# A change to a kernel

A Trainium2 kernel in raw Bass. Each change is traced through the code before it is run; then its result is given, and at the end why.

## The inputs

From the reference program:

~~~python
D_MODEL = 1024
BATCH = 1
SEQ = 512
DEPTH = 1
GRID_W = 64
PLE_DIM = 256
ATT_HEADS = 8
ATT_KV_HEADS = 2
HEAD_DIM = 128
Q_BLOCK = 128
ROPE_THETA = 10000.0
DN_HEADS = 8
DN_DK = 128
DN_DV = 128
CONV_K = 5
CHUNK = 64
EPS = 1e-6
ATT_W = ATT_HEADS * HEAD_DIM
KV_W = ATT_KV_HEADS * HEAD_DIM
DN_KW = DN_HEADS * DN_DK
DN_VW = DN_HEADS * DN_DV
IN_SIZES = (ATT_W, KV_W, KV_W, ATT_W,
            DN_KW, DN_KW, DN_VW, 2 * DN_HEADS, 2 * DN_HEADS, DN_VW,
            D_MODEL, D_MODEL)
IN_W = ATT_W + 2 * KV_W + ATT_W + 2 * DN_KW + DN_VW + 4 * DN_HEADS + DN_VW + 2 * D_MODEL
CTX_LEN = 256
GLA_HEADS = 4
GLA_DK = 64
GLA_DV = 128
GLA_WIDTH = GLA_HEADS * GLA_DV
GATE_RANK = 16
GATE_NORMALIZER = 16.0
POOL_WINDOWS = (2, 4, 8, 16)
POOL_GROUP = 128
POOL_WIDTH = POOL_GROUP * len(POOL_WINDOWS)
MIX_WIDTH = GLA_WIDTH + POOL_WIDTH
Q_COLS = GLA_HEADS * GLA_DK
K_COLS = GLA_HEADS * GLA_DK
V_COLS = GLA_WIDTH
G_COLS = GLA_WIDTH
A_COLS = 2 * GATE_RANK
OFF_K = Q_COLS
def setup_inputs(seed=0):
    out = dict(first_inputs(seed))
    for name, value in second_inputs(seed + 1).items():
        if name != "x":
            out[name + "_2"] = value
    return out
def setup_inputs(seed=0):
    import zlib
    import numpy as np
    out = dict(_drawn_inputs(seed))
    spreads = {}
    factors = {'q_norm': 7.639,
     'k_norm': 8.0,
     'ple_norm': 3.0,
     'norm1_g_2': 3.633,
     'b_decay_2': 3.991,
     'gla_norm_g_2': 23.201,
     'pool_scale_2': 15.747,
     'dn_norm': 5.037,
     'norm_post': 3.817,
     'norm2_g_2': 8.0}
    for name, (base, spread) in spreads.items():
        noise = np.random.default_rng([zlib.crc32(name.encode()), seed]).standard_normal(out[name].shape)
        drawn = base * np.exp(spread * noise) if base else spread * noise
        out[name] = __import__('jax').numpy.asarray(drawn.astype(out[name].dtype))
    for name, factor in factors.items():
        out[name] = (out[name] * factor).astype(out[name].dtype)
    return out
~~~

## The kernel

This version passes the check below. Parts that the changes do not touch are left out, as marked.

~~~python
import itertools
from contextlib import ExitStack
import numpy as np
import concourse.bass as bass
from concourse import mybir
F32 = mybir.dt.float32
U32 = mybir.dt.uint32
ALU = mybir.AluOpType
ACT = mybir.ActivationFunctionType
AXX = mybir.AxisListType.X
P = 128
SEQ, DM = 512, 1024
NT = SEQ // P
KC = DM // P
# ... lines 15 to 21 left out
CTX = 256
NTC = CTX // P
# ... lines 24 to 30 left out
ROUNDS = SEQ // CAP
NOWHERE = 4 * SEQ
NP = 16
RING = 3
O_AQ, O_AK, O_AV, O_AZ = 0, 1024, 1280, 1536
O_DQ, O_DB, O_DZ, O_GA, O_GD = 2560, 5632, 5664, 6688, 7712
O2_Q, O2_K, O2_V, O2_G, O2_A, O2_P = 0, 256, 512, 1024, 1536, 1568
WC = 256
CK = 64
NCK = SEQ // CK
C_ID, C_ONE, C_EPS = 0, 128, 256
C_SEL = C_EPS + 4
C_HEAD = C_SEL + 32
# ... lines 44 to 53 left out
C_N = C_PAIR + 4
# ... lines 55 to 106 left out
def weight_order():
    blocks, slot_group = [], []
    def stream(key, name, col, n):
# ... lines 110 to 120 stand in the diff
        stream(("bra", b), "w_br_att", b * WC, WC)
    slot_group.append((len(blocks), 4))
# ... lines 123 to 170 left out
        self.i, self.per, self.at = None, {}, None
# ... lines 172 to 176 left out
    def did(self, ins, sem=None, also=()):
        sem = self.chain if sem is None else sem
        ins.then_inc(sem, 1)
        self.raised[sem] = self.raised.get(sem, 0) + 1
        self.eng.wait_ge(sem, self.value(self.raised, sem))
        for s in also:
            self.raise_(s)
# ... lines 184 to 190 left out
    def need(self, sem, n=1):
        self.followed[sem] = self.followed.get(sem, 0) + n
        self.eng.wait_ge(sem, self.value(self.followed, sem))
# ... lines 194 to 202 left out
        self.at = (dict(self.raised), dict(self.followed))
# ... lines 204 to 206 left out
        for table, before in ((self.raised, self.at[0]), (self.followed, self.at[1])):
# ... lines 208 to 212 left out
def build(nc, a, out, dumps):
    ctx = ExitStack()
    with ctx:
        def sb(name, *shape):
            return ctx.enter_context(nc.sbuf_tensor(name, [P, *shape], F32))
        def sem(name):
            return ctx.enter_context(nc.semaphore(name))
        const = sb("const", C_N)
# ... lines 221 to 231 left out
        spare = const[:, C_EPS + 3:C_EPS + 4]
# ... lines 233 to 240 left out
        ss = small[:, 0:64]
# ... lines 242 to 249 left out
        gpar = sb("gpar", 3, 16)
        arow = sb("arow", 2, WC)
        wrt = sb("wrt", KC, NG + NE)
# ... lines 253 to 258 stand in the diff
        def at(off, *shape):
            n = int(np.prod(shape))
            assert off + n <= ARENA, (off, n)
            top[0] = off + n
            v = arena[:, off:off + n]
            if len(shape) == 1:
                return v
            names = "abcde"[:len(shape)]
            return v.rearrange(f"p ({' '.join(names)}) -> p {' '.join(names)}",
                               **{k: s for k, s in zip(names[1:], shape[1:])})
        K = 256
        hT = at(0, KC, SEQ)
        mixT = at(16 * K, KC, SEQ)
        B = 32 * K
# ... lines 273 to 275 left out
        oT = at(B, KC, SEQ)
# ... lines 277 to 280 left out
        azs = at(B + 106 * K, KC, SEQ)
# ... lines 282 to 292 left out
        jA = at(top[0], DM)
# ... lines 294 to 300 stand in the diff
        part_a = [at(B + 40 * K + 2 * n * SEQ, 4, WC) for n in range(3)]
# ... lines 302 to 380 left out
        la_at = top[0] = top[0] + DM
# ... lines 382 to 385 left out
        kst_at = top[0]
# ... lines 387 to 392 left out
        swork = at(top[0], 2, 2, 2, P)
# ... lines 394 to 400 stand in the diff
        part_c = [at(147 * K, 4, WC), at(151 * K, 4, WC), at(115 * K, 4, WC)]
# ... lines 402 to 405 left out
        STATES = (4, 5, 0, 3, 1, 2)
# ... lines 407 to 418 stand in the diff
        rgrp = at(top[0], 3, NT, NG)
# ... lines 420 to 448 left out
        index = at(top[0], ROUNDS * NP + 4).bitcast(U32)
        y_index = at(top[0], ROUNDS * NP).bitcast(U32)
        icol = at(top[0], 2).bitcast(U32)
        ycol = at(top[0], 2).bitcast(U32)
# ... lines 453 to 464 left out
        row_k = at(top[0], ROUNDS * NP)
# ... lines 466 to 475 stand in the diff
        mask = arow.rearrange("p a n -> p (a n)").rearrange("p (t x n) -> p t x n", t=NT, x=2)
# ... lines 477 to 488 left out
        y_dram = scratch("y_dram", 2 * SEQ + 1, DM)
        x3_dram = scratch("x3_dram", SEQ, DM)
        gs_dram = scratch("gs_dram", 2, DM)
# ... lines 492 to 498 stand in the diff
            x1_ready x1T_ready x2_ready mod_ready h2_ready hc_ready mT_ready
            k2_ready a2_ready absz_ready lz_ready la_ready bexp_ready qb_ready kexp_ready kst_ready
            sprev_ready sc_ready o2_ready sq2_ready rt2_ready cat_ready x3_raw x3_ready h3_ready lg_ready
# ... lines 502 to 513 left out
        for k in range(2):
            s["ld_pm", k] = sem(f"ld_pm{k}")
# ... lines 516 to 528 left out
        wo23_src = [a["w_blocks"][n_wide + b].rearrange("p (c n) -> p c n", n=WC) for b in range(2)]
        slot_of, before, turn_of, last = [], [], [], {}
# ... lines 531 to 546 left out
        wout_src = a["w_expert_out_2"][0].rearrange("(i x) (p c) n -> i x p c n", x=2, p=P)
# ... lines 548 to 550 left out
        freed_in = [4 if n < RING else 2 if n < 10 else 1 for n in range(NP)]
        freed_by = list(itertools.accumulate(freed_in))
        FREED = freed_by[-1]
# ... lines 554 to 560 stand in the diff
# ... lines 561 to 566 left out
        steps = []
        DEPTH, LATER = 4, 9
        for i in range(NH * NT + LATER - NT + 1):
            if i < NH * NT:
# ... lines 571 to 608 stand in the diff
            return [at_key[what, b], at_key[what, b + 1]]
        def seven_bank(u, k):
            return psv[:, (SEVEN_JOB[u] + k) % 4, :].rearrange("p (j n) -> p j n", j=2)
# ... lines 612 to 642 left out
        def spread(v, n=P):
            return v.unsqueeze(2).broadcast_to([P, v.shape[1], n])
        def over(v, m):
# ... lines 646 to 653 stand in the diff
# ... lines 654 to 687 left out
        products_by = {}
        stage_products = {}
        def await_stage(eng, n):
            eng.wait_ge(s["phase"], 3 * n)
            for r, many in stage_products[n].items():
                eng.wait_ge(s["full_" + r], many)
        block = ctx.enter_context(nc.Block())
        @block.tensor
        def _(pe):
            L = Lane(pe, None)
            jobs = {"v": 0, "s": 0}
# ... lines 699 to 707 left out
            def slot(key):
                n = at_slot[0]
                assert weights[n][0] == key, (weights[n][0], key)
                at_slot[0] += 1
                pe.wait_ge(s["ld_w", slot_of[n]], 16 * turn_of[n])
                return slot_view(n)
            def used(r, *keys):
                for key in keys:
                    products_by["block", at_key[key]] = r, jobs[r]
# ... lines 717 to 727 left out
            def feature_tile(r, w, j, src, kc=KC, n=SEQ):
                o = bank(r)
                product(o[:, 0:n], [(w[:, c, j * P:(j + 1) * P], src[:, c, :]) for c in range(kc)])\
                    .then_inc(s["full_" + r], 1)
# ... lines 732 to 735 left out
            def seven(u, x, part, term, first=False, by_token=False, lower=lambda: None, w=None):
# ... lines 737 to 786 left out
            def turn_chunks(v):
# ... lines 788 to 791 left out
                m.then_inc(s["full_s"], 1)
# ... lines 793 to 795 left out
            ada = [0, 0]
            def ada_rows():
                w = [slot(("ada", ada[0] + n)) for n in range(2)]
                o = bank("s")
                for c in range(KC):
                    for n in range(2):
                        k = 64 * n + 32 * (c % 2)
                        m = mm(o[k:k + 32, 0:WC], csilu[:, c, :], w[n][:, c, :], start=(c < 2), stop=(c >= KC - 2))
                m.then_inc(s["full_s"], 1)
                used("s", ("ada", ada[0]), ("ada", ada[0] + 1))
                ada[0] += 2
            def ada_turn():
                L.need(s["row_ready"])
                o = bank("s")
                for j in range(2):
                    m = mm(o[:, 4 * j:4 * j + 4], arow[:, ada[1] % 2, j * P:(j + 1) * P], fold_pair, start=True,
                           stop=True)
                m.then_inc(s["full_s"], 1)
                ada[1] += 1
# ... lines 815 to 821 left out
            m.then_inc(s["full_s"], 1)
# ... lines 823 to 826 left out
            m.then_inc(s["full_s"], 1)
# ... lines 828 to 834 left out
            L.need(s["hT_ready"])
# ... lines 836 to 845 stand in the diff
            def turn_heads(t):
# ... lines 847 to 869 stand in the diff
                if what == "scores":
                    mm(bank("s"), qkT[:, h, t * P:(t + 1) * P], qkT[:, NH + h // (NH // NKV), :], start=True,
                       stop=True).then_inc(s["full_s"], 1)
# ... lines 873 to 877 left out
                elif what == "ada_turn":
                    ada_turn()
                elif what == "head":
                    L.need(s["pT_ready"], NT)
# ... lines 882 to 887 stand in the diff
            for u in range(U_BRA, U_DZ):
                seven(u, oT, part_a, term_o)
# ... lines 890 to 904 left out
            def off_first(n):
# ... lines 906 to 914 left out
                m.then_inc(s["full_s"], 1)
            def off_second(n):
# ... lines 917 to 923 left out
                m.then_inc(s["full_s"], 1)
# ... lines 925 to 1111 left out
            def decay_rests(t):
# ... lines 1113 to 1116 left out
                m.then_inc(s["full_s"], 1)
            def pool(g):
                pe.wait_ge(s["ld_pm", g % 2], 16 * (g // 2 + 1))
# ... lines 1120 to 1126 left out
            def pool_out(g):
                L.need(s["mT_ready"])
                mm(bank("s"), wpool[:, g, :], pmTs[:, g, :], start=True, stop=True).then_inc(s["full_s"], 1)
# ... lines 1130 to 1132 left out
            pe.wait_ge(s["corner_ready"], N_CORNER[U_QP])
            pe.wait_ge(s["raw_ready"], 3 * U_QP + 2)
            for j in range(2):
                turn("s", [q2tok[:, t, j * P:(j + 1) * P] for t in range(NT)])
            pe.wait_ge(s["raw_ready"], 3 * (U_QP + 1))
# ... lines 1138 to 1148 left out
            def gate_row(c0):
# ... lines 1150 to 1153 left out
                m.then_inc(s["full_s"], 1)
            L.need(s["k2_ready"])
            for n in range(12):
                if n in (0, 4, 6):
# ... lines 1158 to 1163 stand in the diff
                    pe.wait_ge(s["ld_wrt"], 32)
                    o = bank("s")
                    product(o[:, 0:NG + NE], [(mod[:, 24 + c, 0:1].broadcast_to([P, P]), wrt[:, c, :])
                                              for c in range(KC)]).then_inc(s["full_s"], 1)
# ... lines 1168 to 1190 left out
            for m2 in range(2):
# ... lines 1192 to 1203 left out
                for hh in range(2):
# ... lines 1205 to 1211 stand in the diff
                for c in range(KC):
# ... lines 1213 to 1221 left out
            o = bank("s")
# ... lines 1223 to 1228 stand in the diff
                    mm(first[b][:, 0:WC], catT[:, c, 0:P], wo2[b][:, c, :], start=(c == 4), stop=False)
                if b == 1:
                    L.need(s["o2_ready"])
                    assert jobs["s"] == S_NORM, jobs["s"]
                    for h in range(H2):
                        hq = slice(h * 32, (h + 1) * 32)
                        mm(bank("s"), fold[hq, 0:1].broadcast_to([32, P]), rr[hq, :], start=True, stop=True)\
                            .then_inc(s["full_s"], 1)
# ... lines 1237 to 1324 left out
            with pe.Fori(0, rounds) as r:
# ... lines 1326 to 1336 left out
                def turn_pair(n):
                    k = n % 2
                    pe.wait_ge(s[f"xg_k{k}"], r * (HALF * 16) + 16 * (n // 2 + 1))
# ... lines 1340 to 1359 left out
                def second(n, before):
                    k = n % 2
# ... lines 1362 to 1368 stand in the diff
                first(0, None, lambda: turn_pair(1))
# ... lines 1370 to 1407 left out
        def _(sp):
            issued = [0]
            def load(dst, src, name):
                sp.dma_start(dst, src).then_inc(s[name], 16)
# ... lines 1412 to 1422 left out
            def load_win(n, x, part=0, parts=1):
                k = n % RING
                c = slice(part * KC // parts, (part + 1) * KC // parts)
                sp.dma_start(win[2 * k + x][:, c, :], win_src[n, x][:, c, :]).then_inc(s["ld_win", k], 16)
# ... lines 1427 to 1431 left out
                        sp.dma_start(win[2 * k + x][:, c, :], win_src[n, x][:, c, :]).then_inc(signal, 16)
# ... lines 1433 to 1440 stand in the diff
                sp.dma_start(x3_dram[t * P:(t + 1) * P, :], x3[:, t, :]).then_inc(s["ld_tile", t], 16)
            def third_pair(t):
                sp.wait_ge(s["ld_tile", t], 48)
                sp.wait_ge(s["half_ready"], 2 * NT + NTC + t + 1)
# ... lines 1445 to 1461 left out
            await_stage(sp, 3)
# ... lines 1463 to 1475 left out
            await_stage(sp, 4)
# ... lines 1477 to 1482 left out
            for g in range(2):
                sp.dma_start(pm[:, g, :, :], a["c_pool"][:, g, :, :]).then_inc(s["ld_pm", g], 16)
            sp.wait_ge(s["zeroed"], 3)
            for q in range(4):
                for d in range(2):
                    load(wdec[32 * q + RANK * d:32 * q + RANK * (d + 1), d * 256:(d + 1) * 256],
# ... lines 1489 to 1494 stand in the diff
            sp.dma_start(pms[2], a["c_pool"][:, 2, :, :]).then_inc(s["ld_pm", 0], 16)
            sp.wait_ge(s["ld_gs"], 32)
# ... lines 1497 to 1510 stand in the diff
            r, many = products_by["block", len(weights) - 1]
# ... lines 1512 to 1533 stand in the diff
            rounds = rounds_of(sp)
            with sp.Fori(0, rounds) as r:
                def next_win(n):
                    for part in range(pieces[n]):
                        sp.wait_ge(s["win_used"], r * FREED + (freed_by[n - RING] - pieces[n] + 1 + part))
                        if n == NP - 1:
                            load_win_halves(n)
                        else:
# ... lines 1542 to 1550 stand in the diff
                    next_win(n)
                    next_wout(n - 1, n - RING)
                next_wout(NP - 3, NP - 2 - RING)
                next_win(NP - 2)
                next_wout(NP - 2, NP - 1 - RING)
# ... lines 1556 to 1563 stand in the diff
# ... lines 1564 to 1566 left out
                        sp.wait_ge(s["wout_used"], r * NP + used)
                        for x in range(2):
                            sp.dma_start(wout[2 * k + x], wout_src[k, x]).then_inc(s["ld_wout", k], 16)
# ... lines 1570 to 1575 stand in the diff
                sp.wait_ge(s[f"st_y{k}"], rounds * (NP // 2 * 16) + 16 * (1 - k))
# ... lines 1577 to 1582 left out
            for n, t in enumerate(END):
                sp.wait_ge(s["out_ready"], n + 1)
                sp.dma_start(out[0, t * P:(t + 1) * P, :], x3[:, t, :]).then_inc(s["ld_out"], 16)
# ... lines 1586 to 1589 left out
        def _(act):
# ... lines 1591 to 1597 left out
            def evict(dst, n, sig, func=ACT.Copy, **kw):
                b = full()
                src = b[:, 0:n]
                if len(dst.shape) == 3:
                    src = src.rearrange("p (a b) -> p a b", b=dst.shape[2])
                L.did(A(dst, src, func, **kw), s[sig] if sig else None, [s["free_s"]])
# ... lines 1604 to 1606 left out
            ada = [0, 0]
            def ada_rows():
                b = full()
                if not ada[0]:
                    act.wait_ge(s["rows_saved"], 16)
                L.did(A(arow[:, ada[0] % 2, :], b[:, 0:WC], ACT.Copy), s["row_ready"], [s["free_s"]])
                ada[0] += 1
            def ada_turn():
                n = 4 * ada[1]
                b = full()
                L.did(A(mod[:, n:n + 4, :].rearrange("p (w j) n -> p j w n", j=2),
                        b[:, 0:8].rearrange("p (j w n) -> p j w n", j=2, w=2), ACT.Copy), s["mod_ready"], [s["free_s"]])
                ada[1] += 1
# ... lines 1620 to 1629 left out
            def phase(n):
                act.sem_inc(s["phase"])
                await_stage(act, n)
            act.dma_start(const[:, 0:C_HEAD], a["c_masks"][:, 0:C_HEAD]).then_inc(s["ld_const"], 16)
# ... lines 1634 to 1647 left out
            def hold_first(u, held):
                if u:
                    act.wait_ge(s["raw_ready"], 3 * u)
                act.wait_ge(s["mid_ready"], 4 * u + 1)
                L.did(A(held[0], seven_bank(u, 0), ACT.Copy), s["held_ready"])
            def hold_third(u, held):
                act.wait_ge(s["mid_ready"], 4 * u + 3)
                L.did(A(held[1], seven_bank(u, 2), ACT.Copy), s["held_ready"])
            def corner_of(u, dst, func, corner=corner):
                act.wait_ge(s["full_v"], SEVEN_JOB[u] + 1)
                L.did(A(corner(dst, u, 0, 0), seven_bank(u, 0), func), s["corner_ready"])
            def other_of(u, n, dst, func, sig=None, corner=corner):
                j, half = ((1, 1), (0, 1), (1, 0))[n]
                act.wait_ge(s["raw_ready"], 3 * u + n + 1)
                o = corner(dst, u, j, half)
                L.did(A(o, o, func), s[sig] if sig else None)
            def others_of(u, dst, func, sig, corner=corner):
                for n in range(3):
                    other_of(u, n, dst, func, sig if n == 2 else None, corner)
            def head_squares(u, j, n, sig):
                for tile in range(2 * n, 2 * n + 2):
                    for h in range(2 * (SEVEN[u][1] + j), 2 * (SEVEN[u][1] + j) + 2):
                        ins = A(jA[:, (2 * (tile % 2) + h % 2) * HD:(2 * (tile % 2) + h % 2 + 1) * HD], atok[:, tile, h * HD:(h + 1) * HD],
                                ACT.Square, accum_out=qk_sum[:, tile, h:h + 1])
                        if h % 2 and tile % 2:
# ... lines 1673 to 1679 stand in the diff
                    L.did(A(corner_t(atok, u, 0, 0), seven_bank(u, 0), ACT.Copy), s["corner_ready"])
                hold_third(u, held_q)
                if u:
                    act.wait_ge(s["full_v"], SEVEN_JOB[u] + 1)
                    L.did(A(corner_t(atok, u, 0, 0), seven_bank(u, 0), ACT.Copy), s["corner_ready"])
                head_squares(u, 0, 0, None)
                for n, (j, half) in enumerate(((1, 1), (0, 1), (1, 0))):
                    if u == 2 and j:
                        continue
# ... lines 1689 to 1711 stand in the diff
# ... lines 1712 to 1715 left out
                elif what == "turn":
                    act.wait_ge(s["full_v"], V_TURN + i + 1)
# ... lines 1718 to 1720 left out
                elif what == "ada_rows":
# ... lines 1722 to 1729 stand in the diff
                corner_of(u, gates, ACT.Sigmoid)
                others_of(u, gates, ACT.Sigmoid, "gate_ready")
# ... lines 1732 to 1737 left out
            act.wait_ge(s["ld_res"], 32)
# ... lines 1739 to 2017 left out
        def _(pool):
# ... lines 2019 to 2067 left out
            def parts(u, part, unused=lambda: None):
                w = weights_in(u)
                a11, a21, a22 = w[0][:, 0:4, :], w[1][:, 0:4, :], w[1][:, 4:8, :]
                if u:
                    pool.wait_ge(s["mid_ready"], 4 * (u - 1) + 3)
                L.did(TT(part[0], a21, a22, ALU.add), s["part_ready"])
                L.did(TT(part[1], part[0], a11, ALU.subtract), s["part_ready"])
                unused()
                L.did(TT(a21, a11, a21, ALU.subtract), s["part_ready"])
            def last_part(u, part):
                a12 = slot_view(seven_slots(u)[0])[:, 4:8, :]
                if u:
                    pool.wait_ge(s["full_v"], SEVEN_JOB[u - 1] + 2)
                L.did(TT(part[2], a12, part[1], ALU.subtract), s["part_ready"])
            def terms(x, term, n):
# ... lines 2083 to 2086 left out
                    lo, hi = quarter(x, 1, 0), term[1]
# ... lines 2088 to 2099 stand in the diff
            pool.wait_ge(s["full_s"], score_job[6 * NT - 1] + 1)
            for u in range(U_GA, U_BRA):
# ... lines 2102 to 2173 left out
            def second_terms():
                phase(4)
                pool.wait_ge(s["term_q_ready"], 4 * TERM_SET[U_KV][1] + 2)
# ... lines 2177 to 2179 left out
            for u in range(U_VP, U_QP + 1):
# ... lines 2181 to 2188 stand in the diff
                    bounds_check=SEQ, oob_is_err=False).then_inc(s[f"xg_k{k}"], 16)
            def scatter(k, rows_):
                nc.gpsimd.indirect_dma_start(
                    y_dram, bass.IndirectOffsetOnAxis(ycol[:, k:k + 1], 0), rows_, None,
                    bounds_check=2 * SEQ, oob_is_err=False).then_inc(s[f"st_y{k}"], 16)
# ... lines 2194 to 2197 left out
            L.need(s["index_ready"])
# ... lines 2199 to 2204 stand in the diff
                pool.wait_ge(s["ld_tile", t], 48)
# ... lines 2206 to 2228 left out
            def result(i, k):
                nc.gpsimd.tensor_copy(ycol[:, k:k + 1], y_index[:, bass.ds(i * 2 + k, 1)]).then_inc(s["icol_ready"], 1)
                pool.wait_ge(s["yb_ready"], i * 2 + (k + 1))
                pool.wait_ge(s[f"st_y{1 - k}"], i * 16 + (16 + 16 * k))
# ... lines 2233 to 2242 left out
            for k in range(2):
                pool.wait_ge(s[f"xg_k{k}"], last * 16 + 32)
                pool.wait_ge(s[f"st_y{k}"], last * 16 + (32 - 16 * k))
        @block.vector
        def _(dve):
# ... lines 2248 to 2257 left out
            def squares(v, dst, j):
                L.did(V.tensor_tensor_reduce(j, v, v, 1.0, 0.0, ALU.mult, ALU.add, dst))
# ... lines 2260 to 2288 left out
            def add_second(u, held):
                dve.wait_ge(s["held_ready"], 2 * u + 1)
                dve.wait_ge(s["mid_ready"], 4 * u + 2)
                add(held[2], held[0], seven_bank(u, 1), s["add_ready"])
# ... lines 2293 to 2306 left out
            def recombine(u, held, dst, corner=corner):
                add_seventh(u, held)
                raws(u, held, dst, corner)
# ... lines 2310 to 2359 left out
            for t in range(NT):
                k = atok[:, t, 1024:1280].rearrange("p (h n) -> p h n", h=2)
# ... lines 2362 to 2370 stand in the diff
                                    b[:, 0:NKV * P].rearrange("p (h n) -> p h n", h=NKV)), s["kT_ready"], [s["free_v"]])
# ... lines 2372 to 2375 left out
            for i in range(NH * NT + 1):
                if i < NH * NT:
                    dve.wait_ge(s["full_s"], score_job[i] + 1)
# ... lines 2379 to 2381 left out
                if i >= 1:
                    j = i - 1
                    L.need(s["probs_ready"])
# ... lines 2385 to 2393 stand in the diff
            L.raised[s["free_v"]] += NH * NT
# ... lines 2395 to 2786 left out
            L.did(V.reciprocal(rr, rr), s["o2_ready"])
# ... lines 2788 to 2795 stand in the diff
                b = full()
# ... lines 2797 to 2803 stand in the diff
# ... lines 2804 to 2818 left out
# ... lines 2819 to 2825 stand in the diff
                return v.unsqueeze(2).broadcast_to([P, v.shape[1], m])
            def first_largest(hot, at_, v, most, tmp):
# ... lines 2828 to 2844 left out
            L.did(V.tensor_tensor(lexp[:, :, NG], e2, e1, ALU.subtract), s["lg_ready"])
# ... lines 2846 to 2881 left out
            L.did(V.tensor_copy(index[:, first_round], row_k[:, first_round]), s["index_ready"])
# ... lines 2883 to 2917 left out
            with dve.Fori(0, rounds) as r:
# ... lines 2919 to 2930 left out
                for n in range(NP):
# ... lines 2932 to 2940 left out
                    dve.wait_ge(s[f"st_y{k}"], r * (HALF * 16) + (16 + 16 * (n // 2)))
# ... lines 2942 to 2948 stand in the diff
                for k in range(2):
                    L.did(V.scalar_tensor_tensor(x3[:, t, :], ygat[:, k, t, :], ewt[:, t, k:k + 1], x3[:, t, :],
                                                 ALU.mult, ALU.add))
            def add_last(n):
                t = END[n]
                dve.wait_ge(s["last_ready"], MASKED.index(t) + 1)
                add(x3[:, t, :], x3[:, t, :], end_banks(t).rearrange("p c n -> p (c n)"), s["x3_ready"])
            def scaled(n):
# ... lines 2957 to 2961 left out
                L.did(V.scalar_tensor_tensor(x3[:, t, :], x, r, rowf, ALU.mult, ALU.mult), s["out_ready"])
            weighted(0)
# ... lines 2964 to 2969 stand in the diff
            for n in range(1, NT):
                scaled(n)
_OUT = (1, SEQ, DM)
DUMP = []
# ... lines 2974 to 2980 stand in the diff
# ... lines 2981 to 2985 left out
~~~

## The check

Each version is built for the chip and then run in the instruction-level simulator with its race detector on. The run must end, and the outputs must be finite and agree with the reference within bounds. A version can fail by a data race, a semaphore race, a deadlock, NaN or inf, wrong values, a read of memory that it has not written, or a refusal by the build. The simulator fills memory that was never written with NaN and refuses most reads of bytes that still belong to an earlier tile.

## Change 1, to the kernel above

~~~diff
--- before.py
+++ after.py
@@ -110,11 +110,17 @@
         blocks.append((key, name, col, n))
     for b in range(6):
         stream(("qkv", b), "w_in", O_AQ + b * WC, WC)
-    for b in range(4):
-        stream(("az", b), "w_in", O_AZ + b * WC, WC)
     stream("dbda", "w_in", O_DB, 32)
-    for b in range(12):
-        stream(("ada", b), "w_ada_2", b * WC, WC)
+    for what, b in (("az", 0), ("ada", 0), ("ada", 1), ("az", 1)) + tuple(("ada", k) for k in range(2, 8)):
+        if what == "ada":
+            stream(("ada", b), "w_ada_2", b * WC, WC)
+        else:
+            stream(("az", b), "w_in", O_AZ + b * WC, WC)
+    for what, b in (("ada", 8), ("ada", 9), ("az", 2), ("ada", 10), ("ada", 11), ("az", 3)):
+        if what == "ada":
+            stream(("ada", b), "w_ada_2", b * WC, WC)
+        else:
+            stream(("az", b), "w_in", O_AZ + b * WC, WC)
     for b in range(4):
         stream(("ga", b), "w_in", O_GA + b * WC, WC)
     for b in range(4):
@@ -253,6 +259,7 @@
         kcol = sb("kcol", 2, 2, 4)
         gsp = sb("gsp", 2, KC)
         gtrow = sb("gtrow", DM)
+        extra = sb("extra", 3 * DM)
         ARENA = 44100
         arena = sb("arena", ARENA)
         top = [0]
@@ -294,7 +301,6 @@
         assert top[0] <= B + 106 * K, top[0] / K
         HALF_T = SEQ // 2
         part_q = [at(B + 106 * K + 4 * n * K, 4, WC) for n in range(3)]
-        part_z = [at(16 * K + 4 * n * K, 4, WC) for n in range(3)]
         held_q = [at(B + 84 * K + n * SEQ, 2, HALF_T) for n in range(4)]
         term_q = [at(B + 4 * n * K, 4, HALF_T) for n in range(4)]
         gates = at(B + 16 * K, KC, SEQ)
@@ -394,7 +400,7 @@
         qb = at(0, 2, 2, SEQ)
         kb = at(8 * K, 2, 2, SEQ)
         sprev = at(16 * K, 2, 2, 8, P)
-        wo23 = [at(la_at, KC, WC), at(kst_at, KC, WC)]
+        wo23 = [extra[:, 0:KC * WC].rearrange("p (c n) -> p c n", n=WC), at(24 * K, KC, WC)]
         scm01, scm23 = at(G, 4, SEQ), at(B + 66 * K, 4, SEQ)
         scm = [scm01[:, n] for n in range(4)] + [scm23[:, n] for n in range(4)]
         term_c = [at(B + (16 + 4 * n) * K, 4, HALF_T) for n in range(4)]
@@ -407,12 +413,12 @@
         wa2 = at(155 * K, KC, 32)
         q2tok = at(24 * K, NT, WC)
         zab = at(24 * K, 4, 512)
-        rr = zab[:, 0]
+        rr = at(8 * K, SEQ)
         zabs = [at(28 * K, 4, 512)[:, n] for n in range(4)] + [gtrow[:, n * 512:(n + 1) * 512] for n in range(2)]
         x3 = x1
         x3n = at(B, NT, DM)
         h3T = h2T
-        rowf = at(B + 16 * K, DM)
+        rowf = at(B, DM)
         rowg = at(B + 20 * K, DM)
         xg = at(B + 24 * K, 2, DM)
         lg = at(16 * K, NT, 4 + NE)
@@ -466,10 +472,12 @@
         tround = at(top[0], NT, 2)
         wout += [at(top[0], 2, DM), at(16 * K, 2, DM)]
         dummy = const[:, 0:DM]
-        wout_early = {(0, 0): gtrow[:, :], (0, 1): const[:, C_HEAD:C_HEAD + DM]}
+        wout_early = {(RING, 0, 0): gtrow[:, :], (RING, 0, 1): const[:, C_HEAD:C_HEAD + DM],
+                      (RING, 1, 0): extra[:, 0:DM], (RING, 1, 1): extra[:, DM:2 * DM],
+                      (RING + 1, 0, 0): extra[:, 2 * DM:3 * DM], (RING + 1, 0, 1): at(B + 16 * K, DM)}
         def wout_home(n, x, c):
-            if n == RING and (x, c) in wout_early:
-                return wout_early[x, c]
+            if (n, x, c) in wout_early:
+                return wout_early[n, x, c]
             return wout[2 * (n % RING) + x][:, c, :]
         rkept = at(14 * K, NT, 2, CAP)
         mask_t = at(14 * K, NT, P)
@@ -492,7 +500,7 @@
         psv = ctx.enter_context(nc.psum_tensor("psv", [P, 4, 512], F32))
         pss = ctx.enter_context(nc.psum_tensor("pss", [P, 4, 512], F32))
         names = """chain_v chain_s chain_p phase full_v free_v full_s free_s ld_const ld_vecs ld_rope
-            ld_res ld_p ld_ctx ld_small ld_rowf ld_wrt silu_z xn_ready hT_ready
+            ld_res ld_p ld_ctx ld_small ld_rowf ld_wrt ld_wo silu_z xn_ready hT_ready
             rs_in rs_out atok_ready rope_ready qkT_ready negmax_ready probs_ready probsn_ready pT_ready
             oT_ready oz_ready kT_ready ga_ready ga_step gg_ready gG_ready conv_ready silu_ready
             half_ready row_ready sq_ready on_ready dz_ready mixT_ready sums_ready
@@ -554,7 +562,7 @@
         assert FREED == 4 * HALF
         pieces = [1, 1, 4] + [freed_in[n - RING] for n in range(RING, NP)]
         landed_by = [32 * sum(pieces[n % RING:n + 1:RING]) for n in range(NP)]
-        early = {RING: 1}
+        early = {RING: 2, RING + 1: 1}
         wout_by = [16 * sum(2 - early.get(m, 0) for m in range(n % RING, n + 1, RING)) for n in range(NP)]
         per_wout = [wout_by[max(range(k, NP, RING))] for k in range(RING)]
         per_win = [32 * sum(pieces[k::RING]) for k in range(RING)]
@@ -571,38 +579,40 @@
                 steps.append(("scores", i))
             if DEPTH <= i < NH * NT + DEPTH:
                 steps.append(("turn", i - DEPTH))
+            if i in (3, 9, 33, 36):
+                steps.append(("gate", 4 + (3, 9, 33, 36).index(i)))
             if i >= LATER and (i - LATER) % NT == 0:
                 steps.append(("head", (i - LATER) // NT))
-            if i in (1, 3, 10, 16):
+            if i in (2, 16):
                 steps.append(("ada_rows", i))
-            if i in (2, 5, 13, 19):
+            if i in (5, 19):
                 steps.append(("ada_turn", i))
-        S_ATT = 2 + 1 + 8 + 4
-        V_TURN = 15 + NT + 1 + 2
+        S_ATT = 2 + 1 + 8 + 4 + 8
+        V_TURN = 9 + NT + 1 + 2
         score_job = {}
         for what, i in steps:
             if what == "scores":
-                score_job[i] = S_ATT + len(score_job) + sum(w in ("head", "ada_rows", "ada_turn")
+                score_job[i] = S_ATT + len(score_job) + sum(w in ("head", "ada_rows", "ada_turn", "gate")
                                                             for w, _ in steps[:steps.index((what, i))])
         S_MOE = 0
         KK_AT = {8: (0, 1), 9: (2, 3)}
         V_CONV = V_TURN + NH * NT + 12
         V_ON = V_CONV + 24 + 3 + (NCK - 1) * 10 + 2
-        SEVEN = [("qkv", 0), ("qkv", 2), ("qkv", 4), ("az", 0), ("az", 2),
+        SEVEN = [("qkv", 0), ("qkv", 2), ("qkv", 4),
                  ("ga", 0), ("ga", 2), ("bra", 0), ("bra", 2),
                  ("dz", 0), ("dz", 2), ("gd", 0), ("gd", 2), ("brd", 0), ("brd", 2),
                  ("wo", 0), ("wo", 2), ("pleg", 0), ("pleg", 2),
                  ("kv2", 0), ("vp2", 0), ("g2", 0), ("qp2", 0)]
-        U_Q, U_AZ, U_GA, U_BRA, U_DZ, U_GD, U_BRD, U_WO, U_PLEG, U_KV, U_VP, U_G2, U_QP = (
-            SEVEN.index(k) for k in (("qkv", 0), ("az", 0), ("ga", 0), ("bra", 0), ("dz", 0), ("gd", 0), ("brd", 0), ("wo", 0),
+        U_Q, U_GA, U_BRA, U_DZ, U_GD, U_BRD, U_WO, U_PLEG, U_KV, U_VP, U_G2, U_QP = (
+            SEVEN.index(k) for k in (("qkv", 0), ("ga", 0), ("bra", 0), ("dz", 0), ("gd", 0), ("brd", 0), ("wo", 0),
                                      ("pleg", 0), ("kv2", 0), ("vp2", 0), ("g2", 0), ("qp2", 0)))
         N_CORNER = list(itertools.accumulate(k[0] not in ("bra", "brd") for k in SEVEN))
         V_ATT = V_TURN + NH * NT
-        SEVEN_JOB = [2, 5, 8, 11, 14, V_ATT, V_ATT + 3, V_ATT + 6, V_ATT + 9, V_ON, V_ON + 3, V_ON + 14, V_ON + 17, V_ON + 20, V_ON + 23,
+        SEVEN_JOB = [2, 5, 8, V_ATT, V_ATT + 3, V_ATT + 6, V_ATT + 9, V_ON, V_ON + 3, V_ON + 14, V_ON + 17, V_ON + 20, V_ON + 23,
                      V_ON + 26, V_ON + 29, V_ON + 32 + NT, V_ON + 35 + NT + NTC,
                      V_ON + 38 + 2 * NT + NTC, V_ON + 43 + 2 * NT + NTC, V_ON + 46 + 2 * NT + NTC,
                      V_ON + 49 + 2 * NT + NTC]
-        TERM_SET = [("q", 0)] * 5 + [("h", 0)] * 2 + [("h", 1)] * 2 + [("q", 1)] * 4 + [("h", 2)] * 2 + \
+        TERM_SET = [("q", 0)] * 3 + [("h", 0)] * 2 + [("h", 1)] * 2 + [("q", 1)] * 4 + [("h", 2)] * 2 + \
                    [("h", 3)] * 2 + [("h", 4)] * 2 + [("q", 2)] * 4
         def seven_slots(u):
             what, b = SEVEN[u]
@@ -646,8 +656,8 @@
             return v.unsqueeze(1).broadcast_to([P, m, v.shape[1]])
         def by4(v):
             return v.rearrange("p (h n) -> p h n", h=4)
-        S_DECAY = 183
-        S_NORM = 217
+        S_DECAY = 191
+        S_NORM = 225
         def reach(g, t):
             above = WINDOWS[g] // 2
             below = WINDOWS[g] - 1 - above
@@ -836,10 +846,8 @@
             seven(U_Q, hT, part_q, term_q, True, by_token=True, lower=lambda: L.need(s["hT_ready"]))
             L.need(s["hT_ready"], 2)
             pe.wait_ge(s["ld_const"], 32)
-            for u in range(U_Q + 1, U_AZ):
+            for u in range(U_Q + 1, U_GA):
                 seven(u, hT, part_q, term_q, by_token=True)
-            for u in range(U_AZ, U_GA):
-                seven(u, hT, part_z, term_q)
             w = slot("dbda")
             strips(bank("s"), w, hT, SEQ).then_inc(s["full_s"], 1)
             used("s", "dbda")
@@ -847,23 +855,30 @@
                 L.need(s["rope_ready"])
                 for r, h0, n in (("s", 0, 4), ("s", 4, 4), ("v", 8, 2)):
                     turn(r, [atok[:, t, h * HD:(h + 1) * HD] for h in range(h0, h0 + n)])
+            w = slot(("az", 0))
+            feature_tile("s", w, 0, hT)
             ada_rows()
+            feature_tile("s", w, 1, hT)
+            used("s", ("az", 0))
             turn_heads(0)
             ada_turn()
+            w = slot(("az", 1))
+            feature_tile("s", w, 0, hT)
             L.need(s["dbp_ready"])
             o = bank("v")
             for k in range(NT):
                 for x in range(2):
                     m = mm(o[HX[x], k * 32:(k + 1) * 32], dbp[:, chunk(k, x)], fold, start=True, stop=True)
             m.then_inc(s["full_v"], 1)
-            turn_heads(1)
-            ada_rows()
-            turn_heads(2)
-            ada_turn()
-            turn_heads(3)
+            feature_tile("s", w, 1, hT)
+            used("s", ("az", 1))
+            for t in range(1, NT):
+                ada_rows()
+                turn_heads(t)
+                ada_turn()
             L.need(s["qkT_ready"], 2 * NT)
             L.need(s["kT_ready"], NT)
-            pe.wait_ge(s["raw_ready"], 3 * U_AZ)
+            pe.wait_ge(s["raw_ready"], 3 * U_GA)
             assert (jobs["s"], jobs["v"]) == (S_ATT, V_TURN)
             for what, i in steps:
                 h, t = divmod(i, NT)
@@ -882,6 +897,12 @@
                     kv = 1280 + (i // (NH // NKV)) * HD
                     product(bank("s"), [(atok[:, k, kv:kv + HD], pT[:, i % 2, k, :]) for k in range(NT)])\
                         .then_inc(s["full_s"], 1)
+                else:
+                    if i % 2 == 0:
+                        w = slot(("az", i // 2))
+                    feature_tile("s", w, i % 2, hT)
+                    if i % 2:
+                        used("s", ("az", i // 2))
             for u in range(U_GA, U_BRA):
                 seven(u, hT, part_a, term_h)
             L.need(s["oz_ready"], KC)
@@ -1158,6 +1179,7 @@
                     L.need(s["kst_ready"], 2)
                 for g in {0: (0, 1), 1: (2,), 2: (3,)}.get(n, ()):
                     pool_out(g)
+                    products_by["pool_out", g] = jobs["s"]
                 if n in (3, 5):
                     gate_row(0 if n == 3 else 4)
                 if n == 9:
@@ -1205,7 +1227,7 @@
                     m[hh].then_inc(s["full_s"], 1)
             products_by["attention", 0] = jobs["s"]
             wo2 = [slot(("wo2", 0)), slot(("wo2", 1))] + wo23
-            pe.wait_ge(s["ld_small"], 16 * 12)
+            pe.wait_ge(s["ld_wo"], 32)
             def logits(t):
                 o = bank("v")
                 L.need(s["h3_ready"])
@@ -1223,6 +1245,7 @@
             for h in range(H2):
                 m = mm(o[h * 32:(h + 1) * 32, :], ones[:, 0:32], sq4[:, h, :], start=True, stop=True)
             m.then_inc(s["full_s"], 1)
+            products_by["norm_sums", 0] = jobs["s"]
             first = [bank("v") for _ in range(4)]
             for b in range(4):
                 for c in range(4, KC):
@@ -1362,7 +1385,7 @@
                     w, turn_ = ring_turn(n)
                     pe.wait_ge(s["ld_wout", w], r * per_wout[w] + wout_by[n])
                     if n in early:
-                        pe.wait_ge(s["ld_pm", 0], r * 32 + 64)
+                        pe.wait_ge(s["ld_pm", n - RING], r * (32 * early[n]) + (32 * early[n] + 32))
                     pe.wait_ge(s["hidT_ready"], r * NP + (n + 1))
                     second_half((vbank(), vbank()), k, n, before)
                 turn_pair(0)
@@ -1433,8 +1456,8 @@
             def load_wout(n, x):
                 k = n % RING
                 sp.dma_start(wout[2 * k + x], wout_src[n, x]).then_inc(s["ld_wout", k], 16)
-            def load_wout_early(x, c):
-                sp.dma_start(wout_early[x, c], wout_src[RING, x][:, c, :]).then_inc(s["ld_pm", 0], 16)
+            def load_wout_early(n, x, c):
+                sp.dma_start(wout_early[n, x, c], wout_src[n, x][:, c, :]).then_inc(s["ld_pm", n - RING], 16)
             def save(t):
                 sp.wait_ge(s["x3_ready"], t + 1)
                 sp.dma_start(xn_dram[t * P:(t + 1) * P, :], x3n[:, t, :]).then_inc(s["ld_tile", t], 16)
@@ -1489,6 +1512,7 @@
                          a["w_decay_2"][0, d], "ld_small")
             stream_to(("qp2", 1))
             stream_to(("wo2", 1))
+            load(wo23[0], wo23_src[0], "ld_wo")
             sp.wait_ge(s["raw_ready"], 3 * (U_QP + 1))
             sp.dma_start(pms[3], a["c_pool"][:, 3, :, :]).then_inc(s["ld_pm", 1], 16)
             sp.wait_ge(s["full_v"], products_by["pool", 0])
@@ -1497,14 +1521,22 @@
             load(gsp[:, :, :], gs_dram.rearrange("a (p c) -> p a c", p=P), "ld_gs")
             load(wrt[:, :, 0:4], a["w_router_group_2"][0].rearrange("(c p) n -> p c n", p=P), "ld_wrt")
             load(wrt[:, :, 4:36], a["w_router_expert_2"][0].rearrange("(c p) n -> p c n", p=P), "ld_wrt")
-            sp.wait_ge(s["kst_ready"], NT + NTC)
-            load(wo23[0], wo23_src[0], "ld_small")
-            sp.wait_ge(s["sprev_ready"], 1)
-            load(wo23[1], wo23_src[1], "ld_small")
+            sp.wait_ge(s["full_s"], products_by["pool_out", 3])
+            load(wo23[1], wo23_src[1], "ld_wo")
             sp.wait_ge(s["full_s"], products_by["attention", 0])
             for x in range(2):
                 load_win(0, x)
+            for x in range(2):
+                load_wout(0, x)
+            load_win(1, 1)
             load_wout(2, 0)
+            sp.wait_ge(s["full_s"], products_by["norm_sums", 0])
+            for x in range(2):
+                load_wout(1, x)
+            load_wout_early(RING + 1, 0, 0)
+            for k in range(2):
+                sp.wait_ge(s[f"st_y{k}"], 16)
+            load_wout_early(RING, 0, 1)
             for t in range(NT - 1):
                 save(t)
                 third_pair(t)
@@ -1512,22 +1544,11 @@
             sp.wait_ge(s["full_" + r], many)
             load_win(1, 0)
             await_stage(sp, 6)
-            for x in range(2):
-                load_wout(0, x)
             save(NT - 1)
             load(xn_dram[SEQ:, :].rearrange("o (p n) -> (o p) n", p=KC), zero[0:KC, :], "rows_saved")
-            load_win(1, 1)
-            for x in range(2):
-                load_wout(1, x)
-            sp.wait_ge(s["lg_ready"], 1)
-            for k in range(2):
-                sp.wait_ge(s[f"xg_k{k}"], 16)
+            for home in ((RING, 0, 0), (RING, 1, 0), (RING, 1, 1), (RING + 1, 0, 1)):
+                load_wout_early(*home)
             third_pair(NT - 1)
-            for k in range(2):
-                sp.wait_ge(s[f"st_y{k}"], 16)
-            for x, c in wout_early:
-                load_wout_early(x, c)
-            load(rowf, a["final_norm_g_2"].rearrange("(a n) -> a n", a=1).partition_broadcast(P), "ld_rowf")
             sp.wait_ge(s["lexp_ready"], 4)
             sp.wait_ge(s["turns_ready"], 2)
             load_wout(2, 1)
@@ -1542,9 +1563,11 @@
                             for x in range(2):
                                 load_win(n, x, part, pieces[n])
                 def next_wout(n, used):
+                    if early.get(n) == 2:
+                        return
                     sp.wait_ge(s["wout_used"], r * NP + used)
                     for x in range(2):
-                        if n != RING or (x, 0) not in wout_early:
+                        if (n, x, 0) not in wout_early:
                             load_wout(n, x)
                 next_win(RING)
                 for n in range(RING + 1, NP - 2):
@@ -1556,8 +1579,8 @@
                 next_win(NP - 1)
                 next_wout(NP - 1, NP - RING)
                 with sp.If(r + 1 < rounds):
-                    for x, c in wout_early:
-                        load_wout_early(x, c)
+                    for home in wout_early:
+                        load_wout_early(*home)
                     for k in range(RING):
                         used = max(n for n in range(NP) if n % RING == k) + 1
                         sp.wait_ge(s["win_used"], r * FREED + freed_by[used - 1])
@@ -1570,6 +1593,7 @@
             sp.wait_ge(s["win_used"], last_of(sp) * 4 + 3)
             def x3_again(t):
                 sp.dma_start(x3[:, t, :], x3_dram[t * P:(t + 1) * P, :]).then_inc(s["ld_tile", t], 16)
+            load(rowf, a["final_norm_g_2"].rearrange("(a n) -> a n", a=1).partition_broadcast(P), "ld_rowf")
             for t in READ[:2]:
                 x3_again(t)
             for k in range(2):
@@ -1673,7 +1697,7 @@
                             L.did(ins, s[sig] if sig else None)
                         else:
                             L.go(ins)
-            for u in range(U_Q, U_AZ):
+            for u in range(3):
                 hold_first(u, held_q)
                 if u == U_Q:
                     act.wait_ge(s["full_v"], SEVEN_JOB[u] + 1)
@@ -1689,23 +1713,21 @@
                     act.wait_ge(s["raw_ready"], 3 * u + n + 1)
                     head_squares(u, j, half, "atok_ready" if n == 2 else None)
             L.did(A(ss[:, 16:56], ss[:, 16:56], ACT.Sqrt, bias=eps128), s["rs_out"])
-            for u in range(U_AZ, U_GA):
-                hold_first(u, held_q)
-                hold_third(u, held_q)
-                corner_of(u, azs, ACT.Silu)
-                others_of(u, azs, ACT.Silu, "silu_z")
             evict(dbp, SEQ, "dbp_ready")
             def heads_turned(t):
                 for h0 in (0, 4):
                     evict(qkT[:, h0:h0 + 4, t * P:(t + 1) * P], SEQ, "qkT_ready")
+            evict(azs[:, 0, :], SEQ, None)
             ada_rows()
+            evict(azs[:, 1, :], SEQ, None)
             heads_turned(0)
             ada_turn()
-            heads_turned(1)
-            ada_rows()
-            heads_turned(2)
-            ada_turn()
-            heads_turned(3)
+            for j in range(2, 4):
+                evict(azs[:, j, :], SEQ, None)
+            for t in range(1, NT):
+                ada_rows()
+                heads_turned(t)
+                ada_turn()
             for what, i in steps:
                 h, t = divmod(i, NT)
                 if what == "scores":
@@ -1722,8 +1744,12 @@
                     ada_rows()
                 elif what == "ada_turn":
                     ada_turn()
+                elif what == "head":
+                    evict(oT[:, i, :], SEQ, "oT_ready")
                 else:
-                    evict(oT[:, i, :], SEQ, "oT_ready")
+                    evict(azs[:, i, :], SEQ, None)
+            for j in range(KC):
+                L.did(A(azs[:, j, :], azs[:, j, :], ACT.Silu), s["silu_z"])
             for u in range(U_GA, U_BRA):
                 hold_first(u, held_a)
                 hold_third(u, held_a)
@@ -2088,12 +2114,9 @@
                 L.did(TT(term[n], lo, hi, ALU.subtract), s["term_ready"])
             nc.gpsimd.memset(csilu[:, :, :], 0.0).then_inc(s["zeroed"], 1)
             nc.gpsimd.memset(arow[:, :, :], 0.0).then_inc(s["zeroed"], 1)
-            for u in range(U_Q, U_AZ):
+            for u in range(3):
                 parts(u, part_q)
                 last_part(u, part_q)
-            for u in range(U_AZ, U_GA):
-                parts(u, part_z)
-                last_part(u, part_z)
             pool.wait_ge(s["rope_ready"], NT)
             for n in range(4):
                 terms(hT, term_h, n)
@@ -2181,8 +2204,6 @@
                 parts(u, part_c)
                 last_part(u, part_c)
             pool.sem_inc(s["phase"], 2)
-            await_stage(pool, 6)
-            L.did(nc.gpsimd.memset(xg, 0.0))
             def gather(k, rows_):
                 nc.gpsimd.indirect_dma_start(
                     xg[:, k, :], None, xn_dram, bass.IndirectOffsetOnAxis(rows_, 0),
@@ -2199,6 +2220,8 @@
             scatter(0, dummy)
             pool.wait_ge(s["st_y0"], 16)
             scatter(1, dummy)
+            await_stage(pool, 6)
+            L.did(nc.gpsimd.memset(xg, 0.0))
             L.need(s["index_ready"])
             pool.wait_ge(s["rows_saved"], 16 * 2)
             for t in range(NT):
@@ -2362,9 +2385,6 @@
                 mul(k, k, spread(qk_sum[:, t, 8:10]))
             for t in range(NT):
                 rotate(t, 8, 2, turn_k, s["rope_ready"])
-            for u in range(U_AZ, U_GA):
-                add_second(u, held_q)
-                recombine(u, held_q, azs)
             for t in range(NT):
                 b = full()
                 L.did(V.tensor_copy(qkT[:, NH:NH + NKV, t * P:(t + 1) * P],
@@ -2385,9 +2405,9 @@
                     r = small[:, 96 + j:97 + j]
                     L.did(V.reciprocal(r, r))
                     scale(pbs[j % 5], pbs[j % 5], r, s["probsn_ready"])
-            L.need(s["silu_z"], U_GA - U_AZ)
             for j in range(KC):
                 L.need(s["oT_ready"])
+                L.need(s["silu_z"])
                 mul(oT[:, j, :], oT[:, j, :], azs[:, j, :], s["oz_ready"])
             L.need(s["full_v"], NH * NT)
             seen[0] += NH * NT
@@ -2788,8 +2808,9 @@
             for h in range(H2):
                 dve.wait_ge(s["full_s"], S_NORM + H2)
                 mul(catT[:, h, :], catT[:, h, :], pss[:, (S_NORM + h) % 4, :], s["cat_ready"], [s["free_s"]])
+            L.did(V.tensor_copy(ycol, spare.broadcast_to([P, 2])), s["index_ready"])
             L.did(V.memset(zero, 0.0))
-            tmp = scm01[:, 0, 0:WC]
+            tmp, squared = at(17 * K, WC), at(18 * K, DM)
             def turned_x3(t):
                 turned(h3T, t, gain[:, 16:24], None, "h3_ready")
             def logits(t):
@@ -2797,7 +2818,7 @@
                 L.did(V.scalar_tensor_tensor(lg[:, t, :], b[:, 0:NG + NE], ss[:, t:t + 1], lshift, ALU.mult, ALU.add),
                       s["free_v"])
             def norm(t):
-                squares(x3[:, t, :], ss[:, t:t + 1], scm01[:, 2:4, :].rearrange("p a n -> p (a n)"))
+                squares(x3[:, t, :], ss[:, t:t + 1], squared)
                 inv_root(ss[:, t:t + 1], DM)
             for t in range(NT):
                 for b2 in range(4):
@@ -2819,7 +2840,6 @@
             scale(x3n[:, NT - 1, :], x3[:, NT - 1, :], ss[:, NT - 1:NT], s["x3_ready"])
             iota = const[:, C_IOTA:C_IOTA + NE]
             rev = const[:, C_REV:C_REV + EPG]
-            L.did(V.tensor_copy(ycol, spare.broadcast_to([P, 2])), s["index_ready"])
             scale(rthr, iota[:, 1:ROUNDS], float(CAP))
             logits(NT - 1)
             def along(v, m):
@@ -2942,7 +2962,6 @@
                     gated(k, vjob())
                     vjob()
                 L.leave(0)
-            dve.wait_ge(s["ld_rowf"], 16)
             def weighted(n):
                 t = END[n]
                 dve.wait_ge(s["ld_tile", t], 96)
@@ -2964,6 +2983,7 @@
             add_last(0)
             weighted(1)
             add_last(1)
+            dve.wait_ge(s["ld_rowf"], 16)
             scaled(0)
             weighted(3)
             add_last(3)
@@ -2974,7 +2994,7 @@
 def kernel(**inputs):
     import concourse.bacc as bacc
     from concourse.bass_utils import run_bass_kernel_spmd
-    nc = bacc.Bacc("TRN2", target_bir_lowering=False, num_devices=1)
+    nc = bacc.Bacc("TRN2", target_bir_lowering=False, num_devices=1, dynamic_dma_scratch_size=4096)
     masks, rope, pool = shape_constants()
     arrays = laid_out(inputs)
     arrays |= {"c_masks": masks, "c_rope": rope, "c_pool": pool}
~~~

### Trace

1. Hunks in order.
 - Weight stream: `az` blocks interleaved with `ada`.
 - `extra` (3*DM) is added; `part_z` goes.
 - `wo23` moves to `extra[:, 0:2048]` and `at(24 * K, KC, WC)`; `rr` goes to 8K and `rowf` to B.
 - `wout_early` gains homes keyed (n, x, c), in `extra` and B+16K.
 - A semaphore `ld_wo` is added.
 - `early` becomes {3: 2, 4: 1}.
 - Steps gain `gate`; `S_ATT`, `V_TURN`, `SEVEN`, `SEVEN_JOB`, `TERM_SET`, `S_DECAY`, `S_NORM` are renumbered.
 - PE: `az` as `feature_tile` products; `products_by` marks "pool_out" and "norm_sums"; the waits become `ld_wo` and `ld_pm`.
 - SP: `wo23` and expert loads move earlier; the `rowf` load moves after the loop.
 - ACT: `az` evictions, then eight Silu. Pool: `xg` memset moves after the scatters. DVE: `az` recombination goes, the `ycol` copy moves up, `tmp` and `squared` move, the `ld_rowf` wait moves. The build gets `dynamic_dma_scratch_size=4096`.

2. Space. `extra` takes 3*1024*4 = 12288 bytes per partition. The Trainium skill gives a 16 KiB descriptor carveout out of 224 KiB; the new 4096 gives back 16384-4096 = 12288. The growth is zero. Whether the smaller descriptor ring is enough depends on the Pool DMAs; the printed ones are row gathers and scatters. No refusal is shown.

3. Does the PE slot order match the new weight stream? PE asks for dbda, az0, ada0/1, az1, then three `ada_rows` (ada2..7). In the steps, i=2 takes ada8/9, i=3 takes az2 (gate 4, `i % 2 == 0`), i=9 uses gate 5 and frees az2, i=16 takes ada10/11, i=33 takes az3, i=36 gate 7. The stream tuple has ada8, ada9, az2, ada10, ada11, az3. It agrees, and the `slot` assertion holds.

4. Job counts. Before the steps, ring "s" gains four az tiles and goes from 2+2 to 4+4 ada jobs: 15 + 4 + 4 = 23, and `2 + 1 + 8 + 4 + 8` is 23. `V_TURN` loses two units of three: 15 to 9. Up to the end of attention ada stays at 6+6 jobs (2+2 are left in the steps), and az adds 8: 183 to 191 and 217 to 225. The ACT order of evictions is az0, rows, az1, heads, turn, two az tiles, then rows/heads/turn three times. PE's "s" order is the same; the `dbp` product in between is on "v". This closes.

5. Does DVE read `azs` before Silu? ACT makes eight `silu_z` increments, one per j, and DVE's `L.need(s["silu_z"])` inside `for j in range(KC)` follows one each. The Silu for j follows the eviction on ACT through `L.did`, which waits for the increment. Closed.

6. Early expert weights. `ld_pm0` carries pm 0 and pm 2, 32 in all, then four loads for n=3: 32+64 = 96. The wait is r*64 + 64+32, at r=0 96. `ld_pm1` carries pm 1 and pm 3, then two loads for n=4: 64, and the wait is 32+32. `wout_by[3]` = 16*(2+0) = 32; `next_wout(3)` returns without a load. `wout_by[4]` = 16*(2+1) = 48, and only x=1 is loaded. The refill for the next round follows `next_wout(NP - 1, NP - RING)`, which waits for 13 uses, past n=4. Closed.

7. Does the early load into `const[:, C_HEAD:C_HEAD + DM]` (292..1316) meet the `dummy` scatters (0..1024), or `fold`? SP first waits for both `st_y` at 16. Those scatters need `ycol`, which DVE copies after the H2 muls, each waiting for S_NORM + H2 products, the ones that read `fold`. Ordered with respect to those readers. The constants in the range are in left-out lines.

8. `rr = at(8 * K, SEQ)` lies in `kb` (8K..16K), last needed by attention; the norm sums come after it. The new `extra[:, 2*DM:3*DM]` is untouched by `wo23[0]` (0..2048), and the homes over `wo23[0]` are loaded after `await_stage(sp, 6)`. `rowf` at B lies on `x3n`, which is saved before the loop; its load is after the loop. These close on the printed lines.

9. `wo23[1] = at(24 * K, KC, WC)`. K is 256 words, so it covers 6144 to 6144+2048 = 8192. Its neighbour, `sprev = at(16 * K, 2, 2, 8, P)`, starts at word 4096 and has 2*2*8*128 = 4096 words, so it ends at 8192. The second half of `sprev`, index 1 of the first axis, is exactly the bytes of `wo23[1]`. Are the two apart in time?
 - Load: `sp.wait_ge(s["full_s"], products_by["pool_out", 3])`, then `load(wo23[1], wo23_src[1], "ld_wo")`.
 - `pool_out(3)` is issued at n == 2 of the twelve-trip loop that needs `kst_ready`, in front of the remaining products.
 - The attention products over `m2` come after the loop. SP's wait for them, `products_by["attention", 0]`, is the line after the load, not before it.
 - The readers of `wo23[1]` are the wo products after attention, so the loaded bytes must survive the attention phase.

10. Could an earlier SP wait cover it? The old code waited for `kst_ready` and then `sprev_ready`, but for homes at `la_at` and `kst_at`. Both waits are removed. Nothing in the new wait on `full_s` says that DVE has finished with `sprev` or that PE has read it. The earlier SP waits (`ld_gs`, `full_v` for "pool") concern still earlier work. The lines that write and read `sprev` are left out, but the passing code's `sprev_ready` wait, and its name, put the writes around the state products, for use in the attention products. The 8 in the shape is NCK and the 128 the value width, so there is no padding in it.

11. Either order can fail. If the DMA lands first, the state writes overwrite wo weights; if it lands later, but before PE's reads, it overwrites states that PE is to read. No semaphore orders the DMA write with the `sprev` accesses in 6144..8192. That is an unordered DMA write against an engine's write or read of SBUF.

12. The remaining place: `ycol` is now copied before `squared` at 18K..22K is used by `norm`. The chain lg, rgrp begins at 16K; with the lines between rgrp and index left out, whether `ycol` falls inside 18K..22K cannot be formed. The `xg` memset after the dummy scatters is before the gathers on Pool, with `L.did` between.

13. Weighing. The counts, the stream order and the space close. The overlap of step 9 stands on every schedule, because the live ranges of `wo23[1]` and of `sprev[:, 1]` both span attention. The detector should meet it as a conflicting DMA write before wrong values reach the comparison at the end. Forecast: a data race.

Verdict before the run: it fails with a data race (chance of passing: 8 in 100).

### Result

The version failed with a data race.

~~~text
RaceCondition: Single-core race (core 0)
WRITE(arena) without proper synchronization with prior op WRITE(arena) that updates ld_wo to 32, but this WRITE only waited on ld_wo >= 16. The prior op is SDMA packets on HWDGE queue of SP (qSPDynamicHW) engines 0,1,2,3,4,5,6,7,8,9,10,11,12,13,14,15 (#128 on engine 0).
Prior Instruction I-6557 :  SP DMACopy wait:S[full_s]>=217 out=[dt.float32@arena_set+6144:[[44100, 128], [1, 2048]]] in=[dt.float32@w_blocks_set+22544384:[[2048, 128], [1, 2048]]] queue=qSPDynamicHW mode=Copy oob_is_err=True cce_op=AluOpType.bypass single_packet=False ant_dge_precooked=True  update:S[ld_wo]+=16
Current Instruction I-12465 : DVE TensorScalarPtr wait:S[full_v]>=237 out=[dt.float32@arena_set+7040:[[44100, 128], [1, 128]]] in=[dt.float32@arena_set+41520:[[44100, 128], [1, 128]], dt.float32@arena_set+40736:[[44100, 128], [1, 1]], dt.float32@psv_set:[[2048, 128], [1, 128]]] op0=AluOpType.mult reverse0=False op1=AluOpType.add reverse1=False apply_transpose=False is_tensor_scalar_addr=False is_scalar_tensor_tensor=True is_tensor_tensor_scan=False negate_second_output=False  update:S[chain_v]++1
~~~

## Trying a fix

Step 9 found this fault. I-6557 is SP's load of `wo23[1]` at word 6144, released at `full_s` 217; I-12465 is DVE's 128-word write at 7040, which is inside `sprev[:, 1]`. The load has to follow the attention products, so it moves behind the wait already printed for them.

~~~diff
--- before.py
+++ after.py
@@ -1522,7 +1522,6 @@
             load(wrt[:, :, 0:4], a["w_router_group_2"][0].rearrange("(c p) n -> p c n", p=P), "ld_wrt")
             load(wrt[:, :, 4:36], a["w_router_expert_2"][0].rearrange("(c p) n -> p c n", p=P), "ld_wrt")
-            sp.wait_ge(s["full_s"], products_by["pool_out", 3])
+            sp.wait_ge(s["full_s"], products_by["attention", 0])
             load(wo23[1], wo23_src[1], "ld_wo")
-            sp.wait_ge(s["full_s"], products_by["attention", 0])
             for x in range(2):
                 load_win(0, x)
~~~

The last attention product follows every `sprev` write and read, so its `full_s` increment orders both before the load. PE waits for `ld_wo` 32 only after issuing those products, so no cycle arises, and no count or space total changes. The risk is a second fault hidden so far: the early expert loads, the new `rr` home and the moved `squared` rest partly on left-out homes. A pass is more likely than not. Chance of passing: 66 in 100.

The patched version passed the check.

The run confirms that the reordered load passes the simulator's check; the patched version was not run on a chip. The patch cures the fault with a wait already in SP's program and gives up only the overlap of this load with the products between `pool_out(3)` and the end of attention. That those products follow all uses of `sprev` was a likely reading of left-out lines, with which the pass agrees. No other printed place needs mending.

## Why change 1 failed

The message asks for an order between two writes of the same bytes; for right values the load must also come after the last use of the states that lie there. Before the change, `wo23` lay at `la_at` and `kst_at`, and SP waited for `kst_ready` and `sprev_ready` before the two loads. The results can go wrong on a chip too: states may overwrite weights or weights may overwrite states, since the Trainium skill's overview says that engines synchronise only through semaphores.

The trace in hindsight. Steps 9 to 11 decided it, and they hold.

Step 8 says that its cases close on the printed lines. For `rr` that goes too far: the lines that use `kb` are left out, so its last use is inferred.

Step 10's account of who uses `sprev` rested on left-out lines. Step 12's doubt about `ycol` against `squared` was left open; the patched version keeps those lines and passes in the simulator.

To carry over. When a prefetch is moved to a new buffer and its wait is replaced, compute the word range against every buffer at that offset, and check that the new wait follows the last use, read or write, of each overlapping buffer that is used there before the prefetched data. A buffer that is filled there later must be first written only after the readers of the prefetched data are done.
